# A change to a kernel

A Trainium2 kernel in raw Bass. Each change is traced through the code before it is run; then its result is given, and at the end why.

## The inputs

From the reference program:

~~~python
D_MODEL = 1024
BATCH = 1
SEQ = 256
DEPTH = 2
HEAD_DIM = 64
POOL_WIDTH = D_MODEL // 4
POOL_WINDOWS = (2, 4, 8, 16)
N_POOL_GROUPS = len(POOL_WINDOWS)
POOL_GROUP_DIM = POOL_WIDTH // N_POOL_GROUPS
CONV_WIDTH = (3 * D_MODEL) // 8
CONV_KERNEL = 31
SGU_WIDTH = D_MODEL - POOL_WIDTH - CONV_WIDTH
SGU_HEADS = SGU_WIDTH // HEAD_DIM
CHUNK = 128
D_MIX = POOL_WIDTH + CONV_WIDTH + SGU_WIDTH
D_IN = POOL_WIDTH + 2 * CONV_WIDTH + 2 * SGU_WIDTH
D_FF = ((8 * D_MODEL // 3 + 127) // 128) * 128
N_EXPERTS = 8
TOP_K = 2
D_FF_EXPERT = 7 * D_MODEL // 2
N_MOD = 6
EPS = 1e-6
CTX_LEN = 256
GRID_W = 64
HG_WIDTH = D_MODEL // 2
HG_DIM = 128
HG_HEADS = HG_WIDTH // HG_DIM
CHUNK_2 = 64
DA_WIDTH = D_MODEL // 4
DA_HEADS = 4
DA_V = DA_WIDTH // DA_HEADS
DA_QK = DA_V // 2
DA_QK_WIDTH = DA_HEADS * 2 * DA_QK
Q_BLOCK = 128
ROPE_THETA = 10000.0
ROPE_AXIS_DIM = DA_QK // 2
FT_WIDTH = D_MODEL // 4
FT_GROUPS = 4
MIX_WIDTH = HG_WIDTH + DA_WIDTH + FT_WIDTH
def setup_inputs(seed=0):
    out = dict(first_inputs(seed))
    for name, value in second_inputs(seed + 1).items():
        if name != "x":
            out[name + "_2"] = value
    return out
def setup_inputs(seed=0):
    import zlib
    import numpy as np
    out = dict(_drawn_inputs(seed))
    spreads = {}
    factors = {'conv_b': 5.903,
     'conv_ln_b': 4.011,
     'router_b': 4.011,
     'norm_g_2': 3.037,
     'hg_lb_logits_2': 8.0,
     'hg_onorm_2': 8.0,
     'da_subln_2': 8.0}
    for name, (base, spread) in spreads.items():
        noise = np.random.default_rng([zlib.crc32(name.encode()), seed]).standard_normal(out[name].shape)
        drawn = base * np.exp(spread * noise) if base else spread * noise
        out[name] = __import__('jax').numpy.asarray(drawn.astype(out[name].dtype))
    for name, factor in factors.items():
        out[name] = (out[name] * factor).astype(out[name].dtype)
    return out
~~~

## The kernel

This version passes the check below. Parts that the changes do not touch are left out, as marked.

~~~python
import math
from contextlib import ExitStack
import numpy as np
import concourse.bass as bass
from concourse import mybir
ALU = mybir.AluOpType
ACT = mybir.ActivationFunctionType
F32 = mybir.dt.float32
U8 = mybir.dt.uint8
I32 = mybir.dt.int32
AX_X = mybir.AxisListType.X
P = 128
D = 1024
# ... lines 14 to 18 left out
TAPS = 31
PAD = TAPS // 2
SGU_HEADS = 6
# ... lines 22 to 26 left out
E_ = 8
# ... lines 28 to 30 left out
HG = 512
HEADS = 4
# ... lines 33 to 36 left out
ATT_SCALE = 32 ** -0.5
# ... lines 38 to 41 left out
    def up(self, sem, by=1):
        s = id(sem)
        if self.it is None:
            self.n[s] = self.n.get(s, 0) + by
            return self.n[s]
        assert s in self.per, sem
        self.k[s] = self.k.get(s, 0) + by
        return self.it * self.per[s] + (self.n.get(s, 0) + self.k[s])
    def at(self, sem):
        s = id(sem)
        now = self.n.get(s, 0) + self.k.get(s, 0)
        return now if self.it is None else self.it * self.per[s] + now
# ... lines 54 to 66 left out
def on_vector(M, n):
    return M in (1, 3) or (M == 2 and n < 4)
def conds_of(M):
    return (0,) if M < 2 else (1, 2)
# ... lines 71 to 78 stand in the diff
    return 1 if T == 4 else 2
GROUP = 32
GROUPS = 3
CAP = GROUP * GROUPS
# ... lines 83 to 91 left out
def shape_constants():
# ... lines 93 to 106 left out
    for g, w in enumerate(POOL_WINDOWS):
# ... lines 108 to 136 left out
def program(nc, a, out, stages):
    ctx = ExitStack()
    with ctx:
# ... lines 140 to 166 left out
        st = sb("stats", [P, 64])
        eps = sb("eps", [P, 1])
# ... lines 169 to 242 left out
        g_tok = view(14336, 4, HG)
# ... lines 244 to 252 left out
        o_square = part(xn_flat, 1024, 2, HG)
# ... lines 254 to 265 left out
        onorm, subln = row_par[:, 0:P], row_par[:, P:P + 64]
        lam4 = row_par[:, 192:320]
        psum = ctx.enter_context(nc.psum_tensor("banks", [P, 8, 512], F32))
# ... lines 269 to 292 left out
        dve_link = sem("dve_link")
# ... lines 294 to 342 left out
        root_ready = sem("root_ready")
# ... lines 344 to 397 left out
        in_copied = sem("in_copied")
# ... lines 399 to 411 left out
        out_normed = sem("out_normed")
        out_turned = sem("out_turned")
        out_copied = sem("out_copied")
# ... lines 415 to 425 left out
        o_added = [sem(f"o_added{d}") for d in range(2)]
        SCAN = [(2, 3), (3, 2), (0, 1), (1, 0)]
        LAST = 3
# ... lines 429 to 435 stand in the diff
            return f_ch[:, t, FIRST[t], :]
        def o_bank(d):
            return psum[:, d, :]
# ... lines 439 to 448 left out
        def fourier_step(L, n):
            return (n % 2, n // 2) if n < 2 * T_OUT[L] else None
        def start_x(L):
            return sum(2 * T_OUT[m] for m in stages if m < L) + (TX if L >= 2 else 0)
# ... lines 453 to 471 left out
        T_OUT = [2, 2, 4, 2]
# ... lines 473 to 655 left out
        def banks(lo, n=1):
# ... lines 657 to 660 left out
        def _(pe):
# ... lines 662 to 670 left out
            def transpose(dst, src, n=P):
                return pe.transpose(dst, src, ident[0:n, 0:n])
# ... lines 673 to 718 left out
            def warm(n, bank):
                for _ in range(n):
                    pe.matmul(psum[:, bank, :], ones[:, :], ones[:, :].rearrange("p (o n) -> p o n", o=1).to_broadcast((P, 4, P)),
                              start=True, stop=True)
# ... lines 723 to 731 left out
            def turn_tile(t, bank, src=None):
                pe.wait_ge(xn_ready, c.up(xn_ready))
                for k in range(KC):
                    tr = transpose(psum[:, bank + k // 4, (k % 4) * P:(k % 4 + 1) * P],
                                   (xn[:, t % 2, :] if src is None else src)[:, k * P:(k + 1) * P])
                    if k < KC - 1:
                        tag(tr)
                tr.then_inc(xn_turned, 1)
# ... lines 740 to 752 left out
            def project(L, j, w, tiles, place, sem):
# ... lines 754 to 761 left out
            def mixer1(L):
# ... lines 763 to 774 left out
                for h in range(SGU_HEADS):
                    tr = transpose(psum[:, 2 + h // 4, (h % 4) * P:(h % 4 + 1) * P], sgu_raw[:, L * SGU_HEADS + h, :])
                    if h == 0:
                        tag(tr)
                tr.then_inc(sgu_turned, 1)
# ... lines 780 to 819 left out
            def out_proj1(L, w_out):
# ... lines 821 to 831 left out
                for n, (j, at) in enumerate(w_out):
# ... lines 833 to 854 left out
                owed.append(freed_of(L)[w[0]])
                warm(3, 7)
                turn_tile(0, 4)
# ... lines 858 to 878 stand in the diff
                W = T_OUT[L]
                units = [(t, h) for t in range(W) for h in range(HEADS)]
                tiles = [0]
                def tile_bank():
                    n = tiles[0]
                    tiles[0] += 1
                    if n >= 2:
                        pe.wait_ge(in_copied, c.up(in_copied))
# ... lines 887 to 897 left out
                def turn_weights(u):
                    t, h = units[u]
                    pe.wait_ge(attn_w, c.up(attn_w))
                    for kt in range(4 if t < TX else 2):
                        tr = transpose(psum[:, 6, kt * P:(kt + 1) * P], weights[:, u % 2, kt * P:(kt + 1) * P])
                    tr.then_inc(attn_wT, 1)
                def values(u):
# ... lines 905 to 909 left out
                    for n, kt in enumerate(kts):
# ... lines 911 to 956 left out
                for ch in range(4):
                    for t in range(4):
                        tr = transpose(psum[:, 2 + ch, t * P:(t + 1) * P], dqk[:, t, ch * P:(ch + 1) * P])
                tr.then_inc(dqk_turned, 1)
# ... lines 961 to 994 left out
                pe.wait_ge(in_copied, c.up(in_copied, 2))
                pay(0)
                within = W - gates_before(W)
                def gate_part(n, lv):
# ... lines 999 to 1001 left out
                    first = 2 * (len(of) * n + of.index(lv))
                    for at in (first, first + 1):
                        i, k = divmod(at, KC)
                        if k == 0 and i >= 2:
                            pe.wait_ge(in_copied, c.up(in_copied))
# ... lines 1007 to 1041 left out
                def turn_keys(n, d, decayed):
# ... lines 1043 to 1045 left out
                    for h in range(HEADS):
                        tr = transpose(turn_bank(d)[:, h * P:(h + 1) * P], k_dec[:, n % 2, d, h * P:(h + 1) * P])
                    tr.then_inc(kd_turned[d], 1)
                def new_state(n, d):
                    t = SCAN[n][d]
                    pe.wait_ge(kd_ready[d], c.up(kd_ready[d]))
                    for h in range(HEADS):
# ... lines 1053 to 1055 left out
                def outputs(n, d):
# ... lines 1057 to 1062 left out
                    if n and SCAN[n - 1][d] < W:
                        pe.wait_ge(o_added[d], c.up(o_added[d]))
                    for h in range(HEADS):
                        at = slice(h * P, (h + 1) * P)
# ... lines 1067 to 1071 left out
                warm(W, 2)
                for t in range(W):
                    pe.wait_ge(out_normed, c.up(out_normed))
                    if t >= 2:
                        pe.wait_ge(out_copied, c.up(out_copied))
                    for j in range(2):
                        tr = transpose(psum[:, 6 + t % 2, j * P:(j + 1) * P], od_tok[:, t, j * P:(j + 1) * P])
                    tr.then_inc(out_turned, 1)
                for n, step in enumerate(SCAN):
                    decayed = [c.up(sem) if n else 0 for sem in level_qk]
                    for lv in reversed(range(LEVELS)):
# ... lines 1083 to 1095 left out
                        if n == 0 and lv == 2:
                            pe.wait_ge(out_copied, c.up(out_copied, 2))
                        gate_part(n, lv)
                for d in range(2):
                    outputs(LAST, d)
# ... lines 1101 to 1118 stand in the diff
                ffT, _ = ff_space(T)
                with_gu, with_down = mods_of_ffn(L)
                waiting = []
                def ride(loads):
# ... lines 1123 to 1136 left out
                def turn_waiting():
                    while waiting:
                        mods_turn(*waiting.pop(0), 7)
                _, hb_tok = cover_space(T)
# ... lines 1141 to 1147 stand in the diff
                                       start=(k == 0), stop=(k == KC - 1))
# ... lines 1149 to 1157 stand in the diff
                first_u = 2 * len(js)
                for b in range(len(js), 11):
                    j = take(L)
                    for cc in range(2):
# ... lines 1162 to 1167 left out
                        for half, dst in enumerate(ff_banks(u, T)):
# ... lines 1169 to 1177 left out
                        if n == 0:
                            pe.wait_ge(hb_done, hidden + 4)
                            for at, (first, t) in enumerate(cover_tiles(T)):
                                for h in range(2):
                                    lo = (2 * first + h) * T * P + t * P
                                    tr = transpose(psum[:, 4 + lo // 512, lo % 512:lo % 512 + P],
                                                   hb_tok[:, at, h * P:(h + 1) * P])
                            tr.then_inc(cover_turned, 1)
# ... lines 1186 to 1198 left out
                gated = T_OUT[L]
                for s, (n, kb) in enumerate(DOWN):
# ... lines 1201 to 1204 left out
                    for t in range(T):
# ... lines 1206 to 1209 left out
                        bank = down_bank(T, n, t)
# ... lines 1211 to 1259 left out
            def turn_pick():
                pe.wait_ge(chosen, c.up(chosen))
                for ab in range(2):
                    for t in range(TX):
                        tr = transpose(psum[:, 7, (2 * ab + t) * P:(2 * ab + t + 1) * P], pick_w[:, t, ab * P:(ab + 1) * P])
                tr.then_inc(pick_turned, 1)
# ... lines 1266 to 1371 left out
            for n, (height, lo) in enumerate(PACKS):
                tr = transpose(psum[:, 6, lo:lo + height], packs[0:height, n, :], height)
            for n in range(2 * CC):
                tr = transpose(psum[:, 7, n * TAPS:(n + 1) * TAPS], conv_raw[0:TAPS, n * P:(n + 1) * P], TAPS)
            tr.then_inc(packs_turned, 1)
# ... lines 1377 to 1413 left out
        YS, YR = 8, 16
# ... lines 1415 to 1420 left out
        def _(act):
            c = Count()
            def link(ins, sem=None):
                sem = sem or act_link
                ins.then_inc(sem, 1)
                act.wait_ge(sem, c.up(sem))
            def copy_rows(bank):
                act.wait_ge(rows_ready, c.up(rows_ready))
                act.activation(rows[:, :], psum[:, bank, :], ACT.Copy).then_inc(rows_copied, 1)
# ... lines 1430 to 1434 left out
            def copy_gate_rows():
                act.wait_ge(gate_spread, c.up(gate_spread))
                for n in range(2):
                    r = slice(64 * n, 64 * n + 64)
                    ins = act.activation(gate_rows[r, :], psum[r, 2 + n, :], ACT.Copy)
                ins.then_inc(gate_ready, 1)
            def square(src, junk, at, done=ss_ready):
                act.activation(junk, src, ACT.Square, accum_out=st[:, at:at + 1]).then_inc(done, 1)
                act.wait_ge(done, c.up(done))
            def deviation(t, junk):
                square(x[:, t, :], junk, SS + t)
                act.activation(st[:, RS + t:RS + t + 1], st[:, SS + t:SS + t + 1], ACT.Sqrt, bias=eps[:, :], scale=1.0 / D)\
                    .then_inc(root_ready, 1)
# ... lines 1448 to 1450 left out
            def y_square(done, t, n, bank):
                act.wait_ge(done, c.up(done))
                square(psum[:, bank, :], junk_of[2][:, 0:512], YS + 2 * t + n, y_squared)
                first = st[:, YS + 2 * t:YS + 2 * t + 1]
                if n == 0:
                    act.activation(first, first, ACT.Identity, bias=eps[:, :], scale=1.0 / D)
                else:
                    act.activation(st[:, YR + t:YR + t + 1], st[:, YS + 2 * t + 1:YS + 2 * t + 2], ACT.Sqrt, bias=first,
                                   scale=1.0 / D).then_inc(root_ready, 1)
            def norm_copy(L, i, t, bank):
                act.wait_ge(xn_turned, c.up(xn_turned))
                s = t // TX if L >= 2 else 0
                for k in range(KC // 2, KC):
                    ins = act.activation(hT[:, k, t * P:(t + 1) * P], psum[:, bank + 1, (k - 4) * P:(k - 3) * P],
# ... lines 1465 to 1475 stand in the diff
                        c.up(w_out_done, 2)
                        if t:
                            norm_copy(L, 1, t - 1, 4)
                        x_root(t, junk_of[L])
            def mixer1(L):
# ... lines 1481 to 1486 left out
                act.activation(st[:, VR:VR + TX], st[:, AGG + 1:AGG + 2 * TX:2], ACT.Sqrt, bias=eps[:, :])\
                    .then_inc(root_ready, 1)
# ... lines 1489 to 1504 left out
                for j in range(2):
                    ins = act.activation(mixT[:, j, 0:SEQ], psum[:, j, 0:SEQ], ACT.Copy,
                                         scale=cols[:, 96 + 2 * L + j:97 + 2 * L + j])
# ... lines 1508 to 1511 left out
                act.activation(lnw[:, 1, :], psum[:, 7, 0:SEQ], ACT.Sqrt, bias=eps[:, :], scale=1.0 / CONV_W)\
                    .then_inc(root_ready, 1)
# ... lines 1514 to 1516 left out
                for ch in range(CC):
                    g, b = 96 + 10 + 3 * L + ch, 96 + 16 + 3 * L + ch
                    ins = act.activation(mixT[:, 2 + ch, 0:SEQ], conv_y[:, ch, :], ACT.Silu,
                                         bias=cols[:, b:b + 1], scale=cols[:, g:g + 1])
# ... lines 1521 to 1523 left out
            def mixer2(L):
                W = T_OUT[L]
                units = W * HEADS
                def copied(dst, f):
                    act.wait_ge(proj, c.up(proj))
                    act.activation(dst, psum[:, tiles[0] % 2, 0:dst.shape[1]], f).then_inc(in_copied, 1)
                    c.up(in_copied)
                    tiles[0] += 1
                def attention(u):
                    if u < units:
# ... lines 1534 to 1536 left out
                        N = 512 if u // HEADS < TX else SEQ
                        for m in range(2):
                            ins = act.activation(probs[:, m, 0:N], psum[:, 2 + 2 * (u % 2) + m, 0:N], ACT.Exp,
                                                 bias=st[:, NMX[u % 2] + m:NMX[u % 2] + m + 1], scale=ATT_SCALE,
                                                 accum_out=st[:, DEN[u % 2] + m:DEN[u % 2] + m + 1])
                        ins.then_inc(attn_exp, 1)
                    if 0 <= u - 2 < units:
                        act.wait_ge(attn_wT, c.up(attn_wT))
                        n = 4 if (u - 2) // HEADS < TX else 2
                        act.activation(wT[:, (u - 2) % 2, 0:n, :].rearrange("p k q -> p (k q)"),
                                       psum[:, 6, 0:n * P], ACT.Copy).then_inc(attn_wT_sb, 1)
                    if 3 <= u < units + 3 and (u - 3) % HEADS == HEADS - 1:
                        act.wait_ge(attn_o, c.up(attn_o, HEADS))
                        act.activation(od_tok[:, (u - 3) // HEADS, :], psum[:, 7, 0:256], ACT.Copy).then_inc(attn_o_sb, 1)
                tiles = [0]
                for n, (b, t) in enumerate(FIRST_TILES[L]):
                    if n in TURNED_IN[L]:
                        norm_copy(L, 0, TURNED_IN[L][n], 6 if L == 3 else 4)
# ... lines 1555 to 1560 left out
                act.activation(st[:, LAM:LAM + 2], st[:, LAM:LAM + 2], ACT.Exp).then_inc(lam_exp, 1)
                for d in range(2):
                    for h in range(HEADS):
                        n = 4 * d + h
                        act.wait_ge(proj, c.up(proj))
                        act.activation(f_ch[:, :, d, h * P:(h + 1) * P],
                                       psum[:, tiles[0] % 2, :].rearrange("p (t n) -> p t n", t=4), ACT.Sigmoid)\
                            .then_inc(in_copied, 1)
                        c.up(in_copied)
                        tiles[0] += 1
# ... lines 1571 to 1577 left out
                for h in range(HEADS):
                    copied(qT_of[L][:, h, :], ACT.Silu)
                    attention(12 + h)
                attention(16)
                attention(17)
                for t in range(gates_before(W)):
# ... lines 1584 to 1595 stand in the diff
                            .then_inc(out_copied, 1)
                heads_root(64)
                heads = lambda ap: ap.rearrange("p (h n) -> p h n", h=HEADS)
                def keys(n):
                    for d, t in enumerate(SCAN[n]):
                        act.activation(k_dec[:, n % 2, d, :], f_ch[:, t, d, :], ACT.Identity, bias=ones[:, 0:1], scale=-1.0)\
# ... lines 1602 to 1604 left out
                act.wait_ge(in_copied, c.at(in_copied))
                keys(0)
                keys(1)
                heads_out(2, 4, 6)
                for n, step in enumerate(SCAN):
# ... lines 1610 to 1615 left out
                    for d in range(2):
                        if step[d] < W:
                            act.wait_ge(level_put[d], c.up(level_put[d], LEVELS - STRIP_LEVEL))
                            for b in range(4):
                                r = slice(STRIP * b, STRIP * (b + 1))
                                ins = act.activation(heads(scores[r, n % 2, d, :])[:, :, r], near_scores[r, n % 2, d, :]
                                                     .rearrange("p (h n) -> p h n", h=HEADS), ACT.Copy)
# ... lines 1623 to 1626 left out
                    for lv in (1, 0):
                        for d in range(2):
                            if step[d] < W:
# ... lines 1630 to 1633 left out
                                for b in range(1 << lv):
                                    key, query = 2 * m * b + m * d, 2 * m * b + m * (1 - d)
                                    ins = act.activation(
                                        heads(scores[key:key + m, n % 2, d, :])[:, :, query:query + m],
                                        level_bank(d, lv)[key:key + m, 0:HEADS * m].rearrange("p (h n) -> p h n", h=HEADS),
                                        ACT.Copy)
                                ins.then_inc(far_scores[d], 1)
                    for i in range(gates_within(n - 1, W), gates_within(n, W)):
# ... lines 1642 to 1651 stand in the diff
                sg_tok, _ = cover_space(T)
                def copy_groups(i):
                    for M, n in mods_of_step(L, i - 1) if i else ():
                        if on_vector(M, n) and n % 4 == 3:
                            copy_rows(sum_bank(L, i))
                    for M, n in mods_of_step(L, i):
                        if not on_vector(M, n) and n % 4 == 3:
# ... lines 1659 to 1665 stand in the diff
                for b in range(11):
                    if (L, b) == (2, 7):
                        act.wait_ge(bounds_exp_in, 1)
                        logits_of = cols[:, 118:134]
# ... lines 1670 to 1682 left out
                if L == 0:
# ... lines 1684 to 1687 left out
                    for t in range(TX):
                        norm_copy(1, 0, t, (2, 4)[t])
                else:
# ... lines 1691 to 1694 left out
                    for t in range(T):
                        y_square(down_done, t, 1, down_bank(T, 1, t))
                        if L == 2:
                            if t >= 2:
                                norm_copy(3, 0, t - 2, 6)
                            x_root(t, junk_of[2])
            def moe(batch):
                def upper_half():
                    act.wait_ge(gathered, c.up(gathered, 2))
                    for k in range(KC // 2, KC):
                        ins = act.activation(ex_hT[:, k, :], psum[:, 4 + k // 2, (k % 2) * 2 * CAP:(k % 2 + 1) * 2 * CAP],
                                             ACT.Identity, bias=shift_col(1, 1, k, 0), scale=acol[:, 1, 1, 0, k:k + 1])
                    ins.then_inc(ex_act, 2)
                upper_half()
                def expert(half, last=False):
# ... lines 1710 to 1713 left out
                    if half and not last:
# ... lines 1715 to 1767 left out
        def _(dve):
# ... lines 1769 to 1772 left out
            def link(ins, sem=None):
                sem = sem or dve_link
                ins.then_inc(sem, 1)
                dve.wait_ge(sem, c.up(sem))
            def mods_to_columns(M, groups, bank):
                for g in groups:
                    lo = turned_at(M, g)
                    at = lambda ap: ap.rearrange("p (b q) s -> p q b s", q=4)
                    bias = cols[:, 134 + 48 * M + 16 * g:134 + 48 * M + 16 * (g + 1)].rearrange("p (n o) -> p n o", o=1)
# ... lines 1782 to 1841 left out
            def inverse(at):
                dve.wait_ge(root_ready, c.up(root_ready))
                link(dve.reciprocal(st[:, at:at + 1], st[:, at:at + 1]))
            def norm(t, dst=None):
                inverse(RS + t)
                TS(xn[:, t % 2, :] if dst is None else dst, x[:, t, :], st[:, RS + t:RS + t + 1], None, ALU.mult)\
                    .then_inc(xn_ready, 1)
            def norm_copy(L, i, t, bank):
                dve.wait_ge(xn_turned, c.up(xn_turned))
                s = t // TX if L >= 2 else 0
                for k in range(KC // 2):
                    ins = TS(hT[:, k, t * P:(t + 1) * P], psum[:, bank, k * P:(k + 1) * P],
                             acol[:, L % 2, i, s, k:k + 1], shift_col(L, i, k, s), ALU.mult, ALU.add)
                ins.then_inc(hT_dve, 1)
            def gated_add(done, t, n, bank):
                dve.wait_ge(done, c.up(done))
                at = slice(n * 512, (n + 1) * 512)
                link(TT(prod, psum[:, bank, :], gate_bc[:, 0, at], ALU.mult))
# ... lines 1860 to 1865 left out
            def gate_half(done, t, n, bank):
                dve.wait_ge(y_squared, c.up(y_squared))
                at = slice(n * 512, (n + 1) * 512)
                ins = TT(ybuf[:, t, at], psum[:, bank, :], gate_bc[:, t // TX, at], ALU.mult)
# ... lines 1870 to 1873 left out
            def normed_add(t):
                inverse(YR + t)
                STT(x[:, t, :], ybuf[:, t, :], st[:, YR + t:YR + t + 1], x[:, t, :], ALU.mult, ALU.add).then_inc(x_ready, 1)
# ... lines 1877 to 1887 stand in the diff
                    norm(t)
            def mixer1(L):
                dve.wait_ge(proj, c.up(proj, 2))
# ... lines 1891 to 1910 left out
                for t in range(TX):
                    dve.wait_ge(proj, c.up(proj))
                    link(dve.bn_stats(st[:, BN:BN + 6], psum[:, 4 + t, 0:SGU_W]))
                    dve.bn_aggr(st[:, AGG + 2 * t:AGG + 2 * t + 2], st[:, BN:BN + 6]).then_inc(var_ready, 1)
# ... lines 1915 to 1917 left out
                dve.wait_ge(root_ready, c.up(root_ready))
                link(dve.reciprocal(st[:, VR:VR + TX], st[:, VR:VR + TX]))
                if L == 0:
                    dve.wait_ge(late_in, LATE)
                for t in range(TX):
                    v = psum[:, 4 + t, 0:SGU_W]
                    link(TS(v_n[:, t, :], v, st[:, AGG + 2 * t:AGG + 2 * t + 1], st[:, VR + t:VR + t + 1],
# ... lines 1925 to 1935 left out
                for t in range(TX):
                    at = slice(t * P, (t + 1) * P)
# ... lines 1938 to 1952 left out
                dve.wait_ge(root_ready, c.up(root_ready))
# ... lines 1954 to 1960 left out
            def mixer2(L):
                W = T_OUT[L]
                X = lambda ap: ap.rearrange("p (o n) -> p o n", o=1)
                copied = c.at(in_copied)
                c.up(in_copied, len(FIRST_TILES[L]))
                for t in range(TX):
                    dve.wait_ge(in_copied, copied + FIRST_TILES[L].index((0, t)) + 1)
# ... lines 1968 to 1984 left out
                tmp = rope_tmp[:, 0, 0:64].rearrange("p (a d) -> p a d", a=2)
                link(TT(tmp, pairs[:, :, 0, :], pairs[:, :, 1, :], ALU.mult))
                dve.reduce_sum(st[:, LAM:LAM + 2], tmp, AX_X).then_inc(lam_in, 1)
                link(TS(subln, subln, 1.0 - LAM_INIT[L - 2], None, ALU.mult))
                dve.wait_ge(lam_exp, c.up(lam_exp))
                link(TT(st[:, LAM + 2:LAM + 3], st[:, LAM + 1:LAM + 2], st[:, LAM:LAM + 1], ALU.subtract))
                link(TS(st[:, LAM + 2:LAM + 3], st[:, LAM + 2:LAM + 3], -LAM_INIT[L - 2], None, ALU.add))
# ... lines 1992 to 1995 left out
                def attention_max(u):
                    N = 512 if u // HEADS < TX else SEQ
                    dve.wait_ge(attn_scores, c.up(attn_scores))
                    lo, mx, nmx = 2 + 2 * (u % 2), MX[u % 2], NMX[u % 2]
                    link(dve.reduce_max(st[:, mx:mx + 2], psum[:, lo:lo + 2, 0:N], AX_X))
                    TS(st[:, nmx:nmx + 2], st[:, mx:mx + 2], -ATT_SCALE, None, ALU.mult).then_inc(attn_max, 1)
                def attention_weights(u):
                    N = 512 if u // HEADS < TX else SEQ
                    dve.wait_ge(attn_exp, c.up(attn_exp))
                    r, d = RDEN[u % 2], DEN[u % 2]
                    link(dve.reciprocal(st[:, r:r + 2], st[:, d:d + 2]))
                    link(TT(st[:, r + 1:r + 2], st[:, r + 1:r + 2], st[:, LAM + 2:LAM + 3], ALU.mult))
                    if u >= 2:
                        dve.wait_ge(attn_wT, c.up(attn_wT))
                    link(TS(weights[:, u % 2, 0:N], probs[:, 0, 0:N], st[:, r:r + 1], None, ALU.mult))
# ... lines 2011 to 2020 stand in the diff
                def attention_squares(t):
                    dve.wait_ge(attn_o_sb, c.up(attn_o_sb))
                    head_squares(t, od_tok[:, t, :], od_square)
                units = W * HEADS
                for n in range(16):
# ... lines 2026 to 2028 left out
                    if n < 8:
                        if L == 3:
                            dve.wait_ge(in_copied, c.at(in_copied) + 1)
                            forget(n // 4, n % 4)
                        c.up(in_copied)
                        if fourier_step(L, n):
                            c.up(in_copied)
                    if n < units:
                        attention_weights(n)
# ... lines 2038 to 2047 stand in the diff
                        ins = TT(o, o, X(gain).to_broadcast((P, HEADS, width)), ALU.mult)
                        if times is not None:
                            link(ins)
                            ins = TT(tok(t), tok(t), times[:, t, :], ALU.mult)
                        ins.then_inc(out_normed, 1)
                c.up(attn_wT, 2)
                attention_squares(W - 1)
                head_norm(lambda t: od_tok[:, t, :], 64, subln, None)
                dve.wait_ge(in_copied, c.at(in_copied))
                if L == 3:
                    dve.wait_ge(forget_ready, c.up(forget_ready, 8))
                c.up(in_copied, W)
                qT = qT_of[L]
                heads = lambda ap: ap.rearrange("p (h n) -> p h n", h=HEADS)
                near = lambda ap: ap.rearrange("p (h n) -> p h n", h=HEADS)
# ... lines 2063 to 2067 left out
                def start_pair(n):
                    for d, t in enumerate(SCAN[n]):
# ... lines 2070 to 2073 left out
                def whole(n, d):
                    lo = HG - 8 + 4 * (n % 2)
                    return block_prod[:, d, lo:lo + HEADS]
                def level(n, d, lv):
# ... lines 2078 to 2100 left out
                    if want and lv >= STRIP_LEVEL:
                        s = near(near_scores[:, n % 2, d, :])
                        ps = level_bank(d, lv)
                        if lv == LEVELS - 1:
                            diag = eye[:, :].rearrange("p (o n) -> p o n", o=1).to_broadcast((P, HEADS, STRIP))
# ... lines 2106 to 2110 left out
                        mask = X(masks[:, d, lv - STRIP_LEVEL, :]).to_broadcast((P, HEADS, STRIP))
# ... lines 2112 to 2118 left out
                def update_state(n, d):
                    dve.wait_ge(state_ps[d], c.up(state_ps[d]))
                    for h in range(HEADS):
# ... lines 2122 to 2127 left out
                def add_outputs(n, d):
                    t = SCAN[n][d]
                    dve.wait_ge(scan_o[d], c.up(scan_o[d]))
                    if n in (0, 2):
                        ins = dve.tensor_copy(o_tile(t), o_bank(d))
                    else:
                        ins = TT(o_tile(t), o_tile(t), o_bank(d), ALU.add)
                    ins.then_inc(o_added[d], 1)
                for n, step in enumerate(SCAN):
# ... lines 2137 to 2142 left out
                                if SCAN[n - 1][d] < W:
                                    add_outputs(n - 1, d)
                                update_state(n - 1, d)
                for d in range(2):
# ... lines 2147 to 2162 stand in the diff
            def ffn(L, T):
                ffT, sg = ff_space(T)
# ... lines 2165 to 2171 stand in the diff
                    lo, hi = bounds[:, :, 0, :], bounds[:, :, 1, :]
                    if step == 0:
                        link(TT(bound_tmp, lo, hi, ALU.max))
                        TT(lo, lo, bound_tmp, ALU.subtract)
                        TT(hi, hi, bound_tmp, ALU.subtract).then_inc(bounds_exp_in, 1)
                    else:
                        dve.wait_ge(bounds_exp, 1)
                        link(TT(bound_tmp, lo, hi, ALU.add))
                        link(dve.reciprocal(bound_tmp, bound_tmp))
# ... lines 2181 to 2186 left out
                vector_mods(cover_loads(T) - 1, slice(0, 1))
                for u in range(2 * cover_loads(T), FFC):
# ... lines 2189 to 2192 left out
                    if u % 2 == 0:
                        vector_mods(u // 2 - 1, slice(1, None))
                    elif u < FFC - 1:
                        vector_mods(u // 2, slice(0, 1))
                for i in range(10, 11 + len(DOWN)):
                    vector_mods(i, slice(None))
# ... lines 2199 to 2209 left out
                for t in range(T):
# ... lines 2211 to 2213 left out
                    if L == 2 and t >= 2:
                        norm_copy(3, 0, t - 2, 6)
                    if L < 3:
                        norm(t)
                if L == 0:
                    for t in range(T):
                        norm_copy(1, 0, t, (2, 4)[t])
            def route():
# ... lines 2222 to 2231 left out
                bias = router_bias[:, :].rearrange("p (o e) -> p o e", o=1).to_broadcast((P, TX, E_))
# ... lines 2233 to 2366 left out
            for L in stages:
# ... lines 2368 to 2373 left out
                if L == 1:
# ... lines 2375 to 2381 left out
                    dve.tensor_copy(st[:, 60:61], eps[:, :]).then_inc(last_y_copied, 1)
# ... lines 2383 to 2435 left out
~~~

## The check

Each version is built for the chip and then run in the instruction-level simulator with its race detector on. The run must end, and the outputs must be finite and agree with the reference within bounds. A version can fail by a data race, a semaphore race, a deadlock, NaN or inf, wrong values, a read of memory that it has not written, or a refusal by the build. The simulator fills memory that was never written with NaN and refuses most reads of bytes that still belong to an earlier tile.

## Change 1, to the kernel above

~~~diff
--- before.py
+++ after.py
@@ -71,8 +71,10 @@
 FIRST_TILES = {2: [(0, 2), (0, 3), (1, 2), (0, 0), (0, 1), (1, 3), (1, 0), (1, 1)],
                3: [(b, t) for b in range(2) for t in range(4)]}
 TURNED_IN = {2: {2: 0, 3: 1}, 3: {0: 2, 1: 3}}
+def out_order(T):
+    return (2, 3, 0, 1) if T == 4 else (0, 1)
 def cover_tiles(T):
-    return [(0, t) for t in range(4)] if T == 4 else [(b, t) for t in range(2) for b in range(2)]
+    return [(0, t) for t in out_order(4)] if T == 4 else [(b, t) for t in range(2) for b in range(2)]
 def cover_turn(T):
     return 2 if T == 4 else 1
 def cover_loads(T):
@@ -429,7 +431,7 @@
         FIRST = {2: 0, 3: 1, 0: 0, 1: 1}
         MX, NMX, DEN, RDEN, LAM, HS = (24, 52), (26, 54), (28, 56), (30, 58), 32, 36
         def out_bank(L, n, t):
-            return (4, 0, 2, 6)[t] + n if L >= 2 and T_OUT[L] == 4 else (4, 6)[t] + n if L >= 2 else ((0, 1), (6, 2))[t][n]
+            return (2, 6, 4, 0)[t] + n if L >= 2 and T_OUT[L] == 4 else (4, 6)[t] + n if L >= 2 else ((0, 1), (6, 2))[t][n]
         def down_bank(T, n, t):
             return ((4, 5, 0, 1), (2, 3, 4, 5))[n][t] if T == 4 else 2 + 2 * n + t
         def o_tile(t):
@@ -858,21 +860,32 @@
                 rows(1, 1, conv).then_inc(w_out_done, 1)
                 owed.append(freed_of(L)[w[1]])
                 tile_in()
+            def turn_heads(tiles, bank):
+                for i, t in enumerate(tiles):
+                    pe.wait_ge(out_normed, c.up(out_normed))
+                    for h in range(HEADS):
+                        tr = transpose(psum[:, bank + i, h * P:(h + 1) * P], o_tile(t)[:, h * P:(h + 1) * P])
+                    tr.then_inc(out_turned, 1)
             def out_proj(L):
                 j = [take(L), take(L)]
-                for t in range(T_OUT[L]):
+                order = out_order(T_OUT[L])
+                for i, t in enumerate(order):
+                    if T_OUT[L] == 4 and i == 1:
+                        turn_heads(order[2:], 6)
+                    if T_OUT[L] == 4 and i == 2:
+                        pe.wait_ge(out_copied, c.up(out_copied, 2))
                     for n in range(2):
                         for k in range(KC):
                             mm = pe.matmul(psum[:, out_bank(L, n, t), :], mixT[:, k, t * P:(t + 1) * P], ring[j[n]][:, k, :],
                                            start=(k == 0), stop=(k == KC - 1))
                             if k < KC - 1:
                                 tag(mm)
-                            if t and n and k == 3:
-                                if t >= 2:
+                            if i and n and k == 3:
+                                if i >= 2:
                                     tile_in()
-                                turn_tile(t - 1, 4)
+                                turn_tile(order[i - 1], 4)
                         mm.then_inc(w_out_done, 1)
-                        if t == T_OUT[L] - 1:
+                        if i == T_OUT[L] - 1:
                             owed.append(freed_of(L)[j[n]])
                 tile_in()
             def mixer2(L):
@@ -1101,18 +1114,14 @@
                 pe.wait_ge(in_copied, c.up(in_copied, 2))
                 for s in range(W // 2):
                     spread((6, 2)[s], diag_mix[:, s, :, :])
-                for d in range(2):
-                    pe.wait_ge(o_added[d], c.up(o_added[d]))
-                warm(6 if W == 4 else 5, 0)
-                for t in range(W):
-                    if t:
-                        warm(1, 0)
-                    pe.wait_ge(out_normed, c.up(out_normed))
-                    if t >= 2:
-                        pe.wait_ge(out_copied, c.up(out_copied))
-                    for h in range(HEADS):
-                        tr = transpose(psum[:, 4 + t % 2, h * P:(h + 1) * P], o_tile(t)[:, h * P:(h + 1) * P])
-                    tr.then_inc(out_turned, 1)
+                if W == 2:
+                    for d in range(2):
+                        pe.wait_ge(o_added[d], c.up(o_added[d]))
+                    warm(5, 0)
+                else:
+                    for d in range(2):
+                        c.up(o_added[d])
+                turn_heads(out_order(W)[:2], 4)
                 pe.wait_ge(out_copied, c.up(out_copied, 2))
                 pe.wait_ge(gate_ready, c.up(gate_ready, W // 2))
             def ffn(L, T):
@@ -1141,7 +1150,7 @@
                 hidden = c.at(hb_done)
                 js = [take(L) for _ in range(cover_loads(T))]
                 for n, (b, t) in enumerate(cover_tiles(T)):
-                    if t == T - 1 and b == 0:
+                    if t == out_order(T)[-1] and b == 0:
                         tile_in()
                     for k in range(KC):
                         mm = pe.matmul(psum[:, n, :], hT[:, k, t * P:(t + 1) * P], ring[js[b]][:, k, :],
@@ -1149,9 +1158,9 @@
                         if k < KC - 1:
                             tag(mm)
                         if n == cover_turn(T) and k == 3:
-                            turn_tile(T - 1, 4)
+                            turn_tile(out_order(T)[-1], 4)
                     mm.then_inc(gu_done, 1)
-                    if t == T - 1:
+                    if t == out_order(T)[-1]:
                         owed.append(freed_of(L)[js[b]])
                 for loads in with_gu[:len(js)]:
                     ride(loads)
@@ -1465,11 +1474,12 @@
                                          ACT.Identity, bias=shift_col(L, i, k, s), scale=acol[:, L % 2, i, s, k:k + 1])
                 ins.then_inc(hT_act, 1)
             def out_norm(L):
-                for t in range(T_OUT[L]):
+                order = out_order(T_OUT[L])
+                for i, t in enumerate(order):
                     if L >= 2:
                         y_square(w_out_done, t, 0, out_bank(L, 0, t))
-                        if t:
-                            norm_copy(L, 1, t - 1, 4)
+                        if i:
+                            norm_copy(L, 1, order[i - 1], 4)
                         y_square(w_out_done, t, 1, out_bank(L, 1, t))
                         x_root(t, junk_of[2])
                     else:
@@ -1584,12 +1594,12 @@
                     copied(g_tok[:, t, :], ACT.Silu)
                 attention(18)
                 c.up(attn_w)
-                def heads_root(width):
+                def heads_root(width, first=0, tiles=W):
                     act.wait_ge(head_ss, c.up(head_ss))
-                    act.activation(st[:, HS:HS + 4 * W], st[:, HS:HS + 4 * W], ACT.Sqrt, bias=eps[:, :], scale=1.0 / width)\
-                        .then_inc(root_ready, 1)
-                def heads_out(n, lo, bank):
-                    for t in range(W):
+                    at = slice(HS + 4 * first, HS + 4 * (first + tiles))
+                    act.activation(st[:, at], st[:, at], ACT.Sqrt, bias=eps[:, :], scale=1.0 / width).then_inc(root_ready, 1)
+                def heads_out(n, lo, bank, tiles=range(W)):
+                    for t in tiles:
                         act.wait_ge(out_turned, c.up(out_turned))
                         act.activation(mixT[:, lo:lo + n, t * P:(t + 1) * P],
                                        psum[:, bank + t % 2, 0:n * P].rearrange("p (c t) -> p c t", c=n), ACT.Copy)\
@@ -1642,10 +1652,14 @@
                         act.wait_ge(proj, c.up(proj))
                         act.activation(g_tok[:, gates_before(W) + i, :], gate_bank(i), ACT.Silu).then_inc(in_copied, 1)
                         c.up(in_copied)
+                first = out_order(W)[0]
+                heads_root(P, first, 2)
                 for s in range(W // 2):
                     copy_gate(s, (6, 2)[s])
-                heads_root(P)
-                heads_out(4, 0, 4)
+                heads_out(4, 0, 4, (first, first + 1))
+                if W == 4:
+                    heads_root(P, 0, 2)
+                    heads_out(4, 0, 6, (0, 1))
                 out_norm(L)
             def ffn(L, T):
                 ffT, sg = ff_space(T)
@@ -1659,7 +1673,7 @@
                             copy_rows(6)
                 for n in range(4):
                     if n == cover_turn(T):
-                        norm_copy(L, 1, T - 1, 4)
+                        norm_copy(L, 1, out_order(T)[-1], 4)
                     act.wait_ge(gu_done, c.up(gu_done))
                     act.activation(sg_tok[:, n, :], psum[:, n, 0:GU], ACT.Silu).then_inc(silu_done, 1)
                 loads = cover_loads(T)
@@ -1877,11 +1891,12 @@
                 c.up(x_ready)
             def out_norm(L):
                 dve.wait_ge(gate_ready, c.up(gate_ready, max(T_OUT[L] // 2, 1)))
-                for t in range(T_OUT[L]):
+                order = out_order(T_OUT[L])
+                for i, t in enumerate(order):
                     step = gated_add if L < 2 else gate_half
                     step(w_out_done, t, 0, out_bank(L, 0, t))
-                    if t:
-                        norm_copy(L, 1, t - 1, 4)
+                    if i:
+                        norm_copy(L, 1, order[i - 1], 4)
                     step(w_out_done, t, 1, out_bank(L, 1, t))
                     if L >= 2:
                         normed_add(t)
@@ -2011,10 +2026,10 @@
                     STT(weights[:, u % 2, 0:N], probs[:, 1, 0:N], st[:, r + 1:r + 2], weights[:, u % 2, 0:N],
                         ALU.mult, ALU.add).then_inc(attn_w, 1)
                 four = lambda ap: ap.rearrange("p (h n) -> p h n", h=HEADS)
-                def head_squares(t, tok, tmp):
+                def head_squares(t, tok, tmp, last=W - 1):
                     link(TT(tmp, tok, tok, ALU.mult))
                     ins = dve.reduce_sum(st[:, HS + 4 * t:HS + 4 * t + 4], four(tmp), AX_X)
-                    if t == W - 1:
+                    if t == last:
                         ins.then_inc(head_ss, 1)
                     else:
                         link(ins)
@@ -2038,10 +2053,11 @@
                     if n % HEADS == HEADS - 1 and 1 <= n // HEADS < W:
                         attention_squares(n // HEADS - 1)
                 c.up(in_copied, 8)
-                def head_norm(tok, width, gain, times):
+                def head_norm(tok, width, gain, times, tiles=range(W)):
                     dve.wait_ge(root_ready, c.up(root_ready))
-                    link(dve.reciprocal(st[:, HS:HS + 4 * W], st[:, HS:HS + 4 * W]))
-                    for t in range(W):
+                    at = slice(HS + 4 * tiles[0], HS + 4 * (tiles[-1] + 1))
+                    link(dve.reciprocal(st[:, at], st[:, at]))
+                    for t in tiles:
                         r = st[:, HS + 4 * t:HS + 4 * t + 4].rearrange("p (h o) -> p h o", o=1).to_broadcast((P, HEADS, width))
                         o = four(tok(t))
                         link(TT(o, o, r, ALU.mult))
@@ -2147,16 +2163,22 @@
                     dve.wait_ge(level_put[d], c.at(level_put[d]))
                 for s in range(W // 2):
                     diagonal(diag_mix[:, s, :, :], L, 0, s)
+                dve.wait_ge(in_copied, c.at(in_copied))
+                added = [c.up(o_added[d], 3 if L == 2 else 1) for d in range(2)]
+                if W == 4:
+                    for d in range(2):
+                        dve.wait_ge(o_added[d], added[d] - 1)
+                    for t in (2, 3):
+                        head_squares(t, o_tile(t), o_square[:, 1, :], 3)
                 for d in range(2):
                     add_outputs(LAST, d)
-                c.up(o_added[0], 3 if L == 2 else 1)
-                c.up(o_added[1], 3 if L == 2 else 1)
+                if W == 4:
+                    head_norm(o_tile, P, onorm, g_tok, (2, 3))
                 for d in range(2):
-                    dve.wait_ge(o_added[d], c.up(o_added[d]))
-                dve.wait_ge(in_copied, c.at(in_copied))
-                for t in range(W):
-                    head_squares(t, o_tile(t), o_square[:, t % 2, :])
-                head_norm(o_tile, P, onorm, g_tok)
+                    dve.wait_ge(o_added[d], added[d])
+                for t in (0, 1):
+                    head_squares(t, o_tile(t), o_square[:, t, :], 1)
+                head_norm(o_tile, P, onorm, g_tok, (0, 1))
                 for s in range(W // 2):
                     diagonal(diag_ffn[:, s, :, :], L, 1, s)
                 out_norm(L)
@@ -2165,7 +2187,7 @@
                 sg_tok, hb_tok = cover_space(T)
                 for n in range(4):
                     if n == cover_turn(T):
-                        norm_copy(L, 1, T - 1, 4)
+                        norm_copy(L, 1, out_order(T)[-1], 4)
                     dve.wait_ge(silu_done, c.up(silu_done))
                     TT(hb_tok[:, n, :], sg_tok[:, n, :], psum[:, n, GU:2 * GU], ALU.mult).then_inc(hb_done, 1)
                 def lower_bounds(step):
~~~

### Trace

1. Hunks in order.
 - `out_order(4)` = (2,3,0,1), `out_order(2)` = (0,1); `cover_tiles(4)` follows it.
 - `out_bank` for four tiles: (2,6,4,0)[t].
 - PE: new `turn_heads`; `out_proj` walks the order, turning tiles 0,1 into banks 6,7 at i=1 and waiting `out_copied` at i=2.
 - PE end of mixer2: the `o_added` waits and `warm(5, 0)` stay only for W=2; tiles 2,3 turn into banks 4,5.
 - PE ffn: the last tile is `out_order(T)[-1]`.
 - ACT: `out_norm` order; `heads_root`/`heads_out` take tile ranges; two halves for W=4; `norm_copy` of the last tile.
 - DVE: `out_norm` order; `head_squares(last)`; `head_norm(tiles)`; the tail split in halves with `added = [c.up(o_added[d], 3 if L == 2 else 1) ...]`; `norm_copy` of the last tile.

2. Output banks. By position i the tiles 2,3,0,1 take banks 4, 0, 2, 6 (+n). The old code gave 4, 0, 2, 6 to tiles 0..3, so the positions keep their banks. `turn_tile(order[i-1], 4)` writes banks 4,5 at i=1, after `xn_ready`, which follows the reads of tile 2's product. The xn slots t%2 run 0,1,0,1 as before. This closes.

3. Do the early head turns collide with the gates? `spread((6, 2)[s], ...)` fills banks from 6 and 2. PE waits `gate_ready` by 2 before `out_proj`, so ACT has read those banks before tiles 0,1 go into 6 and 7. Tile 1's product reaches 6,7 at i=3, after the `out_copied` wait at i=2.

4. `out_copied` on PE: formerly 1+1 in the loop plus 2, total 4. Now 2 before `out_proj` and 2 at i=2, total 4. ACT increments once per tile: (2,3) from banks 4+t%2 = 4,5, then (0,1) from 6,7. These match `psum[:, bank + i, ...]`. mixT columns of tile 2 are read at i=0 and of tile 3 at i=1, both written by then; tiles 0,1 are read from i=2 on.

5. Is a bank of the last scan outputs overwritten, now that PE does not wait on `o_added` for W=4? `o_bank(d)` is bank 0 or 1, read by `add_outputs(LAST, d)`. Tile 3's product writes banks 0,1 at i=1. PE has by then waited `out_normed` for all four tiles, and those increments come later on the DVE's queue than the adds. The Trainium skill's TensorE page gives DVE a strict FIFO queue. PE keeps its count with `c.up(o_added[d])`: 3 in `outputs` for n=1,2,3, plus 1, makes 4. This closes.

6. Cycle check for W=4. DVE squares 2,3, increments `head_ss`; ACT `heads_root(P, 2, 2)` increments `root_ready`; DVE norms 2,3; PE turns; ACT copies gates and heads 2,3, then waits the second `head_ss`. DVE reaches it without needing PE's product. PE's `turn_heads` at i=1 needs only DVE and ACT. No cycle appears. The HS slices are 44:52 and 36:44 on both engines.

7. FFN cover. Tiles run 2,3,0,1. `tile_in()` in `out_proj` runs at i=2, i=3 and the end, covering tiles 2,3,0; the fourth is at t=1, n=3. At n=2, k=3 tile 1 is turned. The hidden transposes use `t` for the column and `at` for the slot, so order does not matter. For T=2 everything equals the old code.

8. Aliases. `o_square` is `part(xn_flat, 1024, 2, HG)`, both halves written only by DVE in these lines. Tiles 2,3 share half 1, with `link(ins)` between them. The definitions of `ybuf` and the scratch of the last scan step are left out, so overlap with o tiles 0,1, now turned later, cannot be settled here.

9. DVE's `o_added` count. `add_outputs` increments `o_added[d]` once per step with tile < W. L=2: n=0..3, 4 increments per d. L=3: SCAN gives tiles below 2 only for n=2,3, so 2 increments, total 6. The old tail did `c.up(o_added[0], 3 if L == 2 else 1)` and then `dve.wait_ge(o_added[d], c.up(o_added[d]))`, so it waited for 4 and then 6. A further hidden `c.up` would have put those waits above the number of increments and hung the passing version; 3+1 and 1+1 are thus the full count.

10. The new tail takes `added = c.up(o_added[d], 3)` = 3 in L=2, and waits 2, then 3. In L=3 `added` = 3+1 = 4. The extra `c.up` inside the old wait has gone and nothing replaces it. Is the last add covered anyway?

11. L=2: the second wait asks for 3, while the last add is the 4th increment. Between `add_outputs(LAST, d)` and `head_squares(0, ...)` stands `head_norm(o_tile, P, onorm, g_tok, (2, 3))`, which has `link(dve.reciprocal(...))`. That link waits for an instruction behind the adds in a FIFO engine, so the adds have completed. The first wait, 2, covers n=0 and n=1, which are the writes of tiles 2 and 3. L=2 survives.

12. L=3, W=2: both `if W == 4` blocks are skipped. The queue holds `add_outputs(3, 0)` writing tile 1, `add_outputs(3, 1)` writing tile 0 (`SCAN[3] = (1, 0)`), the waits `o_added[0] >= 4` and `o_added[1] >= 4`, then `link(TT(tmp, tok, tok, ALU.mult))` with `tok = o_tile(0)`. Each semaphore already stood at 4 after L=2 and reaches 6 only with the last adds. Even counted from a fresh start, the wait would be 1 of 2. The `in_copied` wait now stands before the adds.

13. So the square of o_tile(0) reads what the directly preceding DVE instruction writes, with no completion wait between them. The Trainium skill's VectorE page says the DRAIN does not make a same-engine read after write safe and that a semaphore is needed; a tail of the preceding output was measured stale. The kernel itself links each such pair. This is an unordered write and read of f_ch in SBUF.

14. Weighing. Banks, turn counts, tile order and cover order close. The unseen aliases of step 8 are only possible faults. The certain one is the `o_added` wait, one increment short in L=2, where the `head_norm` link masks it, and two short in L=3, where it is exposed. The forecast is that the race detector reports a data race between `add_outputs(LAST, 1)` and `head_squares(0, ...)` on Vector.

Verdict before the run: it fails with a data race (chance of passing: 5 in 100).

### Result

The version failed with a data race.

~~~text
RaceCondition: Single-core race (core 0)
READ(sb_arena) without proper synchronization with prior op WRITE(sb_arena) which is DVE instruction #1707, but this READ is only synchronized with DVE instructions through #1704.
Prior Instruction I-19502 : DVE TensorTensor wait:S[scan_o1]>=6 out=[dt.float32@sb_arena_set+4096:[[16384, 128], [1, 512]]] in=[dt.float32@sb_arena_set+4096:[[16384, 128], [1, 512]], dt.float32@banks_set+512:[[4096, 128], [1, 512]]] op=AluOpType.add  update:S[o_added1]++1
Current Instruction I-19505 : DVE TensorTensor wait:S[o_added1]>=4 out=[dt.float32@sb_xn_set+1024:[[2048, 128], [1, 512]]] in=[dt.float32@sb_arena_set+4096:[[16384, 128], [1, 512]], dt.float32@sb_arena_set+4096:[[16384, 128], [1, 512]]] op=AluOpType.mult  update:S[dve_link]++1
  Fil
~~~

## Trying a fix

Steps 10, 12 and 13 found it: I-19505 waits S[o_added1]>=4, so its read is synchronized only through #1704, not I-19502's write, #1707. The message is cut at "Fil". `added` must advance four, then two; the early wait subtracts two, keeping the tile split.

~~~diff
--- before.py
+++ after.py
@@ -2165,8 +2165,8 @@
                     diagonal(diag_mix[:, s, :, :], L, 0, s)
                 dve.wait_ge(in_copied, c.at(in_copied))
-                added = [c.up(o_added[d], 3 if L == 2 else 1) for d in range(2)]
+                added = [c.up(o_added[d], 4 if L == 2 else 2) for d in range(2)]
                 if W == 4:
                     for d in range(2):
-                        dve.wait_ge(o_added[d], added[d] - 1)
+                        dve.wait_ge(o_added[d], added[d] - 2)
                     for t in (2, 3):
                         head_squares(t, o_tile(t), o_square[:, 1, :], 3)
~~~

The early wait in L=2 stays at 2, and the final waits become 4 and then 6, which cover `add_outputs(LAST, d)` in both stages. All counted increments stand earlier on the DVE queue and need only scan outputs already due, so no deadlock is expected. The first message came from L=3, so the L=2 path had been issued by then. What remains is a fault in the rest of L=3 that the race hid. Chance of passing: 90 in 100.

The patched version passed the check.

The run confirms the cure: the final waits now count both last adds, in L=2 as well as L=3, and the rest of L=3 hid no second fault that the check reports (the patched version was not run on a chip). The early wait still asks for 2, so the split into halves stays and nothing of the change is given up. No other printed place needs mending.

## Why change 1 failed

The deciding rule is that a Vector read of what an earlier Vector instruction wrote needs a completion wait or an explicit drain between them; the Trainium skill's VectorE page says that the DRAIN after each op does not make such a read safe, and the detector enforces the order. Before the change, the final wait raised its own count to take in the last add. The stale copy that the page measured on trn2 read only the tail of a tile that the instruction before had just written, while `head_squares(0, ...)` reads the whole tile from its start. The same wait is missing, so a chip may be at risk too, but this kernel was not run on one, and wrong values there are not shown.

The trace in hindsight. The forecast was right, and step 12 decided it, on the counts of steps 9 and 10. Step 9 rested on an inference that no left-out line advances DVE's count; the printed wait value of 4 fits it, and so does the pass of the patched version, whose waits use that full count. Step 8 left the aliases of `ybuf` and the scan scratch open. The patched version keeps that code and passes, so the check raises nothing there; the chip was not run. Step 11's claim that L=2 survives through the `head_norm` link fits a report that names only the L=3 wait.

To carry over. When a wait that advances its own counter, such as `wait_ge(s, c.up(s))`, is split into a precomputed target and later waits, recount the target against all increments for each stage and size, above all where a skipped branch removes the linked instructions that hid a short count.
